# A change to a kernel

A Trainium2 kernel in raw Bass. Each change is traced through the code before it is run; then its result is given, and at the end why.

## The inputs

From the reference program:

~~~python
D_MODEL = 1024
BATCH = 1
SEQ = 128
DEPTH = 1
DEC_BATCH = 1
DEC_SEQ = 1024
PAST_LEN = 128
GRID_W = 64
CONV_WIDTH = D_MODEL // 2
MLSTM_HEADS = 4
MLSTM_DH = (D_MODEL // 2) // MLSTM_HEADS
MLSTM_W = MLSTM_HEADS * MLSTM_DH
MLSTM_CHUNK = 64
N_DIRS = 2
IN_COLS = 3 * CONV_WIDTH + 4 * MLSTM_W + 2 * N_DIRS * MLSTM_HEADS
PEER_HEADS = 8
PEER_DQ = 256
PEER_NKEYS = 128
PEER_N = PEER_NKEYS * PEER_NKEYS
PEER_TOPK = 16
PEER_BLOCK = 128
EPS = 1e-6
kernel_name = 'hymba_shortconv_bimlstm_peer_dit_step'
_drawn_inputs = setup_inputs
def setup_inputs(seed: int = 0) -> dict:
    key = jax.random.key(seed)
    ks = jax.random.split(key, 24)
    nrm = jax.random.normal
    D = D_MODEL
    f = jnp.float32
    return {
        'x_prompt': nrm(ks[0], (BATCH, SEQ, D), f),
        'x_sample': nrm(ks[1], (DEC_BATCH, DEC_SEQ, D), f),
        'state_C': 0.5 * nrm(ks[2], (DEC_BATCH, DEPTH, N_DIRS, MLSTM_HEADS, MLSTM_DH, MLSTM_DH), f),
        'state_n': 0.5 * nrm(ks[3], (DEC_BATCH, DEPTH, N_DIRS, MLSTM_HEADS, MLSTM_DH), f),
        'state_m': nrm(ks[4], (DEC_BATCH, DEPTH, N_DIRS, MLSTM_HEADS), f),
        'c': nrm(ks[5], (DEC_BATCH, D), f),
        'c_ctx': nrm(ks[6], (D,), f),
        'w_ada': 0.5 * D ** -0.5 * nrm(ks[7], (DEPTH, D, 6 * D), f),
        'b_ada': 0.01 * nrm(ks[8], (DEPTH, 6 * D), f),
        'g_norm1': 1.0 + 0.01 * nrm(ks[9], (DEPTH, D), f),
        'w_in': D ** -0.5 * nrm(ks[10], (DEPTH, D, IN_COLS), f),
        'b_igate': 0.1 * nrm(ks[11], (DEPTH, N_DIRS, MLSTM_HEADS), f),
        'b_fgate': 3.0 + 0.1 * nrm(ks[12], (DEPTH, N_DIRS, MLSTM_HEADS), f),
        'conv_w': 3.0 ** -0.5 * nrm(ks[13], (DEPTH, 3, CONV_WIDTH), f),
        'conv_b': 0.01 * nrm(ks[14], (DEPTH, CONV_WIDTH), f),
        'g_mlstm': 1.0 + 0.01 * nrm(ks[15], (DEPTH, MLSTM_HEADS, MLSTM_DH), f),
        'w_out': D ** -0.5 * nrm(ks[16], (DEPTH, D, D), f),
        'g_norm2': 1.0 + 0.01 * nrm(ks[17], (DEPTH, D), f),
        'peer_wq': D ** -0.5 * nrm(ks[18], (DEPTH, D, PEER_HEADS * PEER_DQ), f),
        'peer_k1': (PEER_DQ // 2) ** -0.5 * nrm(ks[19], (DEPTH, PEER_NKEYS, PEER_DQ // 2), f),
        'peer_k2': (PEER_DQ // 2) ** -0.5 * nrm(ks[20], (DEPTH, PEER_NKEYS, PEER_DQ // 2), f),
        'peer_u': D ** -0.5 * nrm(ks[21], (DEPTH, PEER_N, D), f),
        'peer_v': 0.3 * nrm(ks[22], (DEPTH, PEER_N, D), f),
        'g_final': 1.0 + 0.01 * nrm(ks[23], (D,), f),
    }
def setup_inputs(seed=0):
    import zlib
    import numpy as np
    out = dict(_drawn_inputs(seed))
    spreads = {}
    factors = {'state_C': 33.956,
     'state_n': 51.495,
     'state_m': 22.08,
     'g_norm1': 2.841,
     'conv_b': 44.738,
     'g_mlstm': 64.0,
     'g_norm2': 60.64,
     'g_final': 32.042}
    for name, (base, spread) in spreads.items():
        noise = np.random.default_rng([zlib.crc32(name.encode()), seed]).standard_normal(out[name].shape)
        drawn = base * np.exp(spread * noise) if base else spread * noise
        out[name] = __import__('jax').numpy.asarray(drawn.astype(out[name].dtype))
    for name, factor in factors.items():
        out[name] = (out[name] * factor).astype(out[name].dtype)
    return out
~~~

## The kernel

This version passes the check below. Parts that the changes do not touch are left out, as marked.

~~~python
from contextlib import ExitStack
import concourse.bass as bass
from concourse import mybir
ALU = mybir.AluOpType
ACT = mybir.ActivationFunctionType
F32 = mybir.dt.float32
U32 = mybir.dt.uint32
X = mybir.AxisListType.X
P = 128
D = 1024
KC = D // P
NT = 9
TOK = NT * P
BANK = 512
HEADS = 4
# ... lines 16 to 19 left out
KEYS = 128
EPS = 1e-6
LOW = -1.0e30
DROPPED = -3.0e38
KINDS = 7
CG, XG, BG, Q, K, V, OG = range(KINDS)
GATES = 4 * HEADS
THIRDS = 3
THIRD = TOK // THIRDS
NEG_U_PARTS = ((0, 0, P + BANK), (32, P + BANK, TOK))
DECAY_PARTS = ((64, 0, P + BANK), (96, P + BANK, TOK))
TIME_ROWS = (0, 32, 64, 96)
def carry_wait(nc, t, engine):
    spot = t["carry"]
    if engine == "act":
        nc.scalar.copy(spot[:, 0:1], t["ident"][:, 0:1])
    elif engine == "pool":
# ... lines 37 to 42 stand in the diff
    FULL, MODS = 2, 3
    ROWS = 3 * 32 + 2
    HALF = KC // 2
    with ExitStack() as own:
        def sb(name, shape):
            return own.enter_context(nc.sbuf_tensor(name, shape, F32))
        def psum(name, shape):
# ... lines 50 to 55 stand in the diff
        xt, square, st = sb("xt", [P, NT, D]), sb("square", [P, D]), sb("st", [P, NT, 4])
        g1, gain, shift = sb("g1", [P, KC]), sb("gain", [P, KC, 2]), sb("shift", [P, KC, 2])
        diag = sb("rstd_diag", [P, NT, P])
        ps_mod, ps_col = [psum(f"ps_mod{j}", [P, BANK]) for j in range(MODS)], psum("ps_col", [P, FIRST, P])
        ps = [psum(f"psn{j}", [P, KC, P]) for j in range(FULL)]
        cond_in, bias_in, g1_in = sem("cond_in"), sem("bias_in"), sem("g1_in")
# ... lines 62 to 68 stand in the diff
        mod_out = sem("mod_out")
        def condition(i):
            return min(i, 1)
        def place(i, k):
            return hT[:, k, i * P:(i + 1) * P]
        with nc.Block() as block:
            @block.sync
            def _(sp):
                sp.dma_start(cond[:], t["cond"]).then_inc(cond_in, 16)
                def load_piece(j):
                    if j >= SLOTS:
                        sp.wait_ge(piece_used, j - SLOTS + 1)
                    sp.dma_start(wada[:, j % SLOTS], t["w_ada"][j]).then_inc(piece_in[j % SLOTS], 16)
                def load_x(i):
                    sp.dma_start(xt[:, i], t["x"][i]).then_inc(x_in[i], 16)
                load_piece(0)
                load_piece(1)
                sp.dma_start(g1[:], t["g_norm1"]).then_inc(g1_in, 16)
                load_x(0)
                sp.wait_ge(mod_zeroed, 1)
                b_rows = t["b_ada"].rearrange("(j q n) -> q j n", q=4, n=P)
                for q in range(4):
                    sp.dma_start(mod[32 * q:32 * q + 2], b_rows[q].partition_broadcast(2)).then_inc(bias_in, 16)
                load_piece(2)
                load_x(1)
                load_piece(3)
                for i in range(2, NT):
                    load_x(i)
                for tensor, name in zip(gates, ("w_gate", "b_gate", "m0")):
# ... lines 98 to 103 stand in the diff
                    sp.dma_start(mod_rows[q], mod[32 * q:32 * q + 2]).then_inc(mod_out, 16)
                sp.wait_ge(mod_out, 64)
            @block.gpsimd
            def _(pool):
                nc.gpsimd.memset(mod[:], 0.0).then_inc(mod_zeroed, 1)
                nc.gpsimd.memset(ident[:], 1.0)
                pool.drain()
                nc.gpsimd.affine_select(out=ident[:], in_=ident[:], compare_op=ALU.is_equal, fill=0.0,
                                        base=0, pattern=[[-1, P]], channel_multiplier=1).then_inc(started, 1)
            @block.scalar
            def _(act):
                act.wait_ge(cond_in, 16)
                nc.scalar.activation(silu[:], cond[:], ACT.Silu).then_inc(silu_done, 1)
                def root(i):
                    act.wait_ge(meansq, i + 1)
                    nc.scalar.activation(st[:, i, 2:3], st[:, i, 1:2], ACT.Sqrt).then_inc(rooted, 1)
                def evict_low(i):
                    act.wait_ge(turned, i + 1)
                    c = condition(i)
                    for k in range(HALF):
                        last = nc.scalar.activation(place(i, k), ps[i % FULL][:, k], ACT.Identity,
                                                    bias=shift[:, k, c:c + 1], scale=gain[:, k, c:c + 1])
                    last.then_inc(low_evicted, 1)
# ... lines 127 to 129 left out
                for i in range(NT):
                    evict_low(i)
                    if i + 3 < NT:
                        root(i + 3)
            @block.tensor
            def _(pe):
                def multiply(j):
                    pe.wait_ge(piece_in[j % SLOTS], 16 * (j // SLOTS) + 16)
                    if j >= MODS:
                        pe.wait_ge(biased, j - MODS + 1)
                    for k in range(KC):
                        for q in range(4):
                            last = nc.tensor.matmul(ps_mod[j % MODS][32 * q:32 * q + 2, 0:P], silu[:, k, :],
# ... lines 143 to 145 left out
                def turn(i):
                    pe.wait_ge(scaled, i + 1)
                    if i >= FULL:
                        pe.wait_ge(low_evicted, i - FULL + 1)
                        pe.wait_ge(high_evicted, i - FULL + 1)
                    for k in range(KC):
                        last = nc.tensor.matmul(ps[i % FULL][:, k], xt[:, i, k * P:(k + 1) * P], diag[:, i],
                                                start=True, stop=True)
                    last.then_inc(turned, 1)
                pe.wait_ge(ps_zeroed, MODS)
                pe.wait_ge(silu_done, 1)
                multiply(0)
                multiply(1)
                turn(0)
                multiply(2)
                turn(1)
                multiply(3)
                for j in range(FIRST):
                    pe.wait_ge(biased, j + 1)
                    last = nc.tensor.transpose(ps_col[:, j, 0:ROWS], mod[0:ROWS, j, :], ident[0:ROWS, 0:ROWS])
                last.then_inc(columns_done, 1)
# ... lines 167 to 174 stand in the diff
                    dve.wait_ge(piece_used, j + 1)
                    nc.vector.tensor_tensor(mod[0:ROWS, j, :], ps_mod[j % MODS][0:ROWS, 0:P], mod[0:ROWS, j, :],
                                            ALU.add).then_inc(biased, 1)
                def scale(i):
                    dve.wait_ge(x_in[i], 16)
                    nc.vector.tensor_tensor_reduce(out=square[:], in0=xt[:, i], in1=xt[:, i], scale=1.0,
                                                   scalar=0.0, op0=ALU.mult, op1=ALU.add, accum_out=st[:, i, 0:1])
                    dve.drain()
                    nc.vector.tensor_scalar(st[:, i, 1:2], st[:, i, 0:1], 1.0 / D, EPS, ALU.mult,
                                            ALU.add).then_inc(meansq, 1)
                    dve.wait_ge(rooted, i + 1)
                    nc.vector.reciprocal(st[:, i, 3:4], st[:, i, 2:3])
                    dve.drain()
                    nc.vector.tensor_scalar(diag[:, i], ident[:], st[:, i, 3:4], None,
                                            ALU.mult).then_inc(scaled, 1)
                def evict_high(i):
                    dve.wait_ge(turned, i + 1)
                    c = condition(i)
                    for k in range(HALF, KC):
                        last = nc.vector.tensor_scalar(place(i, k), ps[i % FULL][:, k], gain[:, k, c:c + 1],
                                                       shift[:, k, c:c + 1], ALU.mult, ALU.add)
                    last.then_inc(high_evicted, 1)
                for j in range(MODS):
                    nc.vector.memset(ps_mod[j][:, 0:P], 0.0).then_inc(ps_zeroed, 1)
# ... lines 199 to 202 left out
                scale(0)
                scale(1)
                bias(2)
                bias(3)
                scale(2)
                dve.wait_ge(g1_in, 16)
                dve.wait_ge(columns_done, 1)
                for j in range(2):
                    ks = slice(4 * j, 4 * j + 4)
                    column = ps_col[:, j, :].rearrange("p (q r) -> p q r", r=32)[:, :, 0:2]
                    nc.vector.tensor_copy(shift[:, ks], column)
                for j in range(2):
                    ks = slice(4 * j, 4 * j + 4)
                    column = ps_col[:, 2 + j, :].rearrange("p (q r) -> p q r", r=32)[:, :, 0:2]
                    nc.vector.scalar_tensor_tensor(out=gain[:, ks], in0=column, scalar=1.0,
                                                   in1=g1[:, ks].unsqueeze(2).to_broadcast([P, 4, 2]),
# ... lines 219 to 224 stand in the diff
                        scale(i + 3)
                    if i:
                        bias(i + 3)
def mod_vector(t, cond, v):
    return t["mod"][cond, v * D:(v + 1) * D].partition_broadcast(P)
def context_stage(nc, ctx, t, ident, hT, gates, s, room, cx, og0, cg0):
    W = DH + 1
    HD = HEADS * DH
    NL = NT - 1
    ORDER = (3, 2, 1, 0)
    wg, gb, m0 = gates
    w, qT, kT, vT = s["w"], s["qT"], s["kT"], s["vT"]
    times, cols, masks, select = s["times"], s["cols"], s["masks"], s["select"]
    conv, gm = s["conv"], s["gm"]
    h2 = s["ch2"]
    with ExitStack() as own:
        def sb(name, shape, dt=F32):
            return own.enter_context(nc.sbuf_tensor(name, shape, dt))
        def psum(name, shape):
            return own.enter_context(nc.psum_tensor(name, shape, F32))
        def sem(name):
            return ctx.enter_context(nc.semaphore(name))
# ... lines 247 to 255 left out
        chunks = lambda a: a.rearrange("h (c n) -> h c n", c=NT)
        chunks_of = lambda a: a.rearrange("h (c n) -> h c n", n=P)
        cp = room[:, 11 * TOK:11 * TOK + KINDS * HD].rearrange("p (i h n) -> p i h n", i=KINDS, h=HEADS)
        ktok, sT, hsum = (sb(n, [P, HEADS, P])[:] for n in ("ctx_ktok", "ctx_sT", "ctx_hsum"))
        vtok = sb("ctx_vtok", [P, HEADS, W])[:]
        seen = vT[:].rearrange("p (d h n) -> p d h n", d=2, h=HEADS)
        kw = kT[:].rearrange("p (d h n) -> p d h n", d=2, h=HEADS)
        h2T = sb("ctx_h2T", [P, KC, P])
        cat = h2T[:]
        new, tmp = sb("new", [P, 2, HEADS, W]), sb("ctx_tmp", [P, HEADS, P])
        ends, newm = sb("ends", [HEADS, 3, NT]), sb("newm", [HEADS, 2])
        den, st = sb("ctx_den", [P, 2, HEADS]), sb("ctx_st", [P, 4])
        qs, sc = sb("ctx_qs", [P, 2, 2, P]), sb("ctx_sc", [P, 2, KEYS])
        keys = sb("ctx_keys", [P, 2, KEYS])
        val, ind = sb("ctx_val", [P, 2, TOPK]), sb("ctx_ind", [P, 2, TOPK], U32)
        work = sb("ctx_work", [P, 2 * TOPK * TOPK])
        cand, cand2 = work[:, 0:TOPK * TOPK], work[:, TOPK * TOPK:]
        sc2 = work[:, TOPK * TOPK:].rearrange("p (s k) -> p s k", s=2)
        onehot = work[:].rearrange("p (k j) -> p k j", j=TOPK)
        best, pos = sb("ctx_best", [P, TOPK]), sb("ctx_pos", [P, TOPK], U32)
        where, picked = sb("ctx_where", [P, 2, TOPK], U32), sb("ctx_picked", [P, 2, TOPK])
# ... lines 277 to 283 stand in the diff
        pp = [psum(f"ctx_pp{j}", [P, 2 * BANK]) for j in range(2)]
        def heads(b):
            return four[:, b].rearrange("p (h n) -> p h n", h=HEADS)
        def wide(b):
            return four[:, b:b + 2, 0:2 * W].rearrange("p b (h n) -> p b h n", h=2)
# ... lines 289 to 296 stand in the diff
        sides_done, sides_taken = sem("c_sides_done"), sem("c_sides_taken")
        spread, argued, exped = sem("c_spread"), sem("c_argued"), sem("c_exped")
        weighted, ready = sem("c_weighted"), sem("c_ready")
        kv_done, kv_taken, num_done, num_taken = sem("c_kv_done"), sem("c_kv_taken"), sem("c_num_done"), sem("c_num_taken")
        h_meansq, h_rooted, h_ready, h_turned = sem("c_h_meansq"), sem("c_h_rooted"), sem("c_h_ready"), sem("c_h_turned")
        cat_ready, mixed, mix_read = sem("c_cat_ready"), sem("c_mixed"), sem("c_mix_read")
        meansq, rooted, normed, turned, h2T_ready = (sem(n) for n in ("c_meansq", "c_rooted", "c_normed", "c_turned",
                                                                     "c_h2T_ready"))
        wq_in, q_done, q_copied = t["piece_in"], sem("c_q_done"), sem("c_q_copied")
        WQ_BASE = 3 * 16
        s_done, s_copied, sc_read = sem("c_s_done"), sem("c_s_copied"), sem("c_sc_read")
        chosen, softened = sem("c_chosen"), sem("c_softened")
        first_done, first_taken = sem("c_first_done"), sem("c_first_taken")
        state_out = sem("c_state_out")
        late, late_in = t["late"], t["x_in"][0]
        with nc.Block() as block:
            @block.sync
            def _(sp):
                for n, h in enumerate(ORDER):
# ... lines 316 to 323 stand in the diff
                        sp.dma_start(h2[:], t["g_norm2"].partition_broadcast(P)).then_inc(vec_in, 16)
                sp.wait_ge(g_args, 2)
                sp.dma_start(t["new_m"], newm[:]).then_inc(state_out, 16)
                sp.wait_ge(g_turned, 1)
                for a in range(2):
                    sp.dma_start(wo[:, :, a * BANK:(a + 1) * BANK],
                                 t["w_out"][:, :, a * BANK:(a + 1) * BANK]).then_inc(wo_in, 16)
                for vector, v in ((gain, 4), (gate1, 2), (shift, 3)):
                    sp.dma_start(vector, mod_vector(t, 0, v)).then_inc(vec_in, 16)
                sp.dma_start(x1, t["x"][0]).then_inc(vec_in, 16)
                for d in range(2):
                    sp.wait_ge(kv_taken, d + 1)
                    sp.dma_start(t["new_C"][d].rearrange("h k v -> k h v"), new[:, d, :, 0:DH]).then_inc(state_out, 16)
                    for h in range(HEADS):
                        sp.dma_start(t["new_n"][d, h], new[:, d, h, DH:W]).then_inc(state_out, 16)
                sp.wait_ge(mixed, 1)
                for h in range(PH):
# ... lines 341 to 352 left out
            def _(pool):
# ... lines 354 to 359 left out
                nc.gpsimd.affine_select(out=masks[:, 0], in_=masks[:, 0], compare_op=ALU.is_ge, fill=0.0,
                                        base=0, pattern=[[1, P]], channel_multiplier=-1)
                nc.gpsimd.affine_select(out=masks[:, 1], in_=masks[:, 1], compare_op=ALU.is_ge, fill=0.0,
                                        base=0, pattern=[[-1, P]], channel_multiplier=1)
                for at in TIME_ROWS:
                    pool.drain()
                    nc.gpsimd.affine_select(out=select[at:at + HEADS], in_=select[at:at + HEADS],
                                            compare_op=ALU.is_equal, fill=0.0, base=0,
                                            pattern=[[-1, HEADS], [0, P]], channel_multiplier=1)
                pool.drain()
                nc.gpsimd.memset(t["junk"][:, 0:1], 1.0).then_inc(consts, 1)
                pool.wait_ge(state_out, 16 * 12)
                pool.wait_ge(chosen, 1)
                for k in range(cx["early"]):
                    nc.gpsimd.indirect_dma_start(
                        out=cx["ring"][k], out_offset=None, in_=t["uv_rows"],
                        in_offset=bass.IndirectOffsetOnAxis(ap=expert[:, 0, k:k + 1], axis=0),
# ... lines 377 to 390 stand in the diff
                        rows = slice(32 * j, 32 * j + GATES)
                        for kind in range(4):
                            first = 32 * j + HEADS * kind
                            last = nc.tensor.matmul(four[32 * kind:32 * kind + HEADS, j, 0:THIRD],
                                                    ident[rows, first:first + HEADS], raw[rows], start=True, stop=True)
                    last.then_inc(g_proj, 1)
# ... lines 397 to 409 stand in the diff
                    pe.wait_ge(head_taken, HEADS)
                    for b, kind in ((0, K), (1, V)):
                        for h in range(HEADS):
                            last = nc.tensor.transpose(heads(b)[:, h], cp[:, kind, h], ident[:])
                        last.then_inc(sides_done, 1)
                    for h in range(HEADS):
                        last = nc.tensor.matmul(heads(2)[:, h], cp[:, K, h], cp[:, Q, h], start=True, stop=True)
                    last.then_inc(sides_done, 1)
                def project_half(n, kind, half):
                    if n >= 2:
                        pe.wait_ge(first_taken, n - 1)
                    a, b = half * BANK, (half + 1) * BANK
                    for k in range(KC):
                        last = nc.tensor.matmul(pp[n % 2][:, a:b], w[:, kind, k, :], hT[:, k, P + a:P + b],
                                                start=(k == 0), stop=(k == KC - 1))
                    last.then_inc(first_done, 1)
                def project_first(n, kind):
                    for half in range(2):
                        project_half(n, kind, half)
# ... lines 429 to 445 left out
                for d in range(2):
                    for kind, src in enumerate((gmb, em)):
                        for c in range(NT):
                            at = ((d * 2 + kind) * NT + c) * HEADS
# ... lines 450 to 474 left out
                for a in range(2):
                    for k in range(KC):
                        last = nc.tensor.matmul(four[:, a], cat[:, k, :], wo[:, k, a * BANK:(a + 1) * BANK],
# ... lines 478 to 481 left out
                for k in range(KC):
                    last = nc.tensor.transpose(four[:, 2 + k // 4, (k % 4) * P:(k % 4 + 1) * P],
                                               h2[:, k * P:(k + 1) * P], ident[:])
                last.then_inc(turned, 1)
                def query(h):
# ... lines 487 to 489 left out
                    for half in range(2):
                        for k in range(KC):
                            last = nc.tensor.matmul(four[:, h % 2, half * P:(half + 1) * P],
# ... lines 493 to 495 left out
                def score(h):
# ... lines 497 to 499 left out
                    for half in range(2):
                        last = nc.tensor.matmul(four[:, 2 + h % 2, half * P:(half + 1) * P], qs[:, h % 2, half, :],
# ... lines 502 to 519 left out
            def _(act):
# ... lines 521 to 526 left out
                def take_head(n):
                    h = ORDER[n]
                    act.wait_ge(kind_used, (n + 1) * KINDS)
                    src = pp[n % 2][:, 0:KINDS * P].rearrange("p (i n) -> p i n", i=KINDS)
                    nc.scalar.copy(cp[:, 0:3, h, :], src[:, 0:3])
                    nc.scalar.activation(cp[:, Q, h, :], src[:, Q], ACT.Copy, scale=float(DH) ** -0.5)
                    nc.scalar.copy(cp[:, K:OG + 1, h, :], src[:, K:OG + 1]).then_inc(head_taken, 1)
# ... lines 534 to 549 left out
                by_kind = ps_cols[:, 0:16 * NT].rearrange("p (a b n) -> p a b n", a=2, b=2)
# ... lines 551 to 566 left out
                nc.scalar.copy(h2T[:], four[:, 2:4].rearrange("p b (k n) -> p (b k) n", n=P)).then_inc(h2T_ready, 1)
                def take_query(h):
# ... lines 569 to 571 left out
                    nc.scalar.copy(qs[:, h % 2], four[:, h % 2, 0:2 * P].rearrange("p (s n) -> p s n", s=2))\
                        .then_inc(q_copied, 1)
                def take_scores(h):
# ... lines 575 to 577 left out
                    nc.scalar.copy(sc[:], four[:, 2 + h % 2, 0:2 * P].rearrange("p (s n) -> p s n", s=2))\
# ... lines 579 to 584 left out
                for h in range(PH):
                    if h + 1 < PH:
                        take_query(h + 1)
                    take_scores(h)
                    if h == 0:
                        act.wait_ge(first_done, 2)
                        nc.scalar.copy(vT[:], pp[0][:]).then_inc(first_taken, 1)
                    if h == 4:
                        act.wait_ge(first_done, 4)
                        nc.scalar.copy(kT[:], pp[1][:]).then_inc(first_taken, 1)
                    if h == 6:
                        act.wait_ge(q_done, 5)
                        act.wait_ge(first_done, 6)
                        nc.scalar.activation(og0, pp[0][:], ACT.Sigmoid).then_inc(first_taken, 1)
                    if h:
                        soften(h - 1)
                act.wait_ge(first_done, 8)
                nc.scalar.copy(cg0, pp[1][:]).then_inc(first_taken, 1)
                soften(PH - 1)
                act.wait_ge(first_done, 10)
# ... lines 605 to 620 stand in the diff
                    last = nc.vector.tensor_scalar(out.rearrange("h (j n) -> h j n", j=THIRDS),
                                                   four[at:at + HEADS, 0:THIRDS, 0:THIRD], gb[at:at + HEADS, :], None,
                                                   ALU.add)
                    if n == 3:
                        dve.drain()
                        nc.vector.memset(t["carry"][:, 2:3], 0.0).then_inc(g_forget, 1)
                last.then_inc(gp_taken, 1)
                dve.wait_ge(g_log, 1)
                for d in range(2):
                    nc.vector.scalar_tensor_tensor(out=gf[d], in0=gf[d], scalar=0.0, in1=lg[d], op0=ALU.min,
                                                   op1=ALU.subtract)
                dve.drain()
                for d in range(2):
                    run = (lambda a: a) if d == 0 else (lambda a: a[:, ::-1])
                    end = P - 1 if d == 0 else 0
                    nc.vector.tensor_tensor_scan(out=run(bsum), data0=keep, data1=run(gf[d]), initial=0.0,
                                                 op0=ALU.mult, op1=ALU.add)
# ... lines 638 to 646 left out
                    first = 1 if d == 0 else NT - 1
# ... lines 648 to 651 left out
                    src = slice(1, NT - 1) if d == 0 else slice(NT - 1, 1, -1)
                    dst = slice(2, NT) if d == 0 else slice(NT - 2, 0, -1)
# ... lines 654 to 656 left out
                    before = ends[:, 2, :].unsqueeze(2).to_broadcast([HEADS, NT, P])
# ... lines 658 to 669 left out
                dve.wait_ge(head_taken, HEADS)
# ... lines 671 to 743 left out
                nc.vector.tensor_tensor(h2[:], four[:, 0:2].rearrange("p b n -> p (b n)"), gate1, ALU.mult)\
# ... lines 745 to 815 left out
BODY = ["ktok", "og", "vtok", "s", "u0", "a0", "cg", "kv0", "xg", "num0", "k", "a1", "u1", "bg", "kv1", "q",
        "num1", "v", "hT"]
# ... lines 818 to 834 left out
def mixer_stage(nc, ctx, t, ident, hT, s, cx, wo, gfin, wo_in):
    W = DH + 1
    NL = NT - 1
# ... lines 838 to 841 left out
    with ExitStack() as own:
        def sb(name, shape):
            return own.enter_context(nc.sbuf_tensor(name, shape, F32))
        def sem(name):
            return ctx.enter_context(nc.semaphore(name))
        w, qT, kT, vT = s["w"], s["qT"], s["kT"], s["vT"]
# ... lines 848 to 863 left out
        region = [cx["banks"][:, 3 * r * BANK:3 * (r + 1) * BANK] for r in range(2)]
        mix0 = region[1][:, 0:2 * BANK]
        cat0 = s["cat0"]
        cat0_ready, gfin_in = t["started"], t["x_in"][2]
        w_in = s["w_in"]
# ... lines 869 to 895 left out
        def wide_at(name, c):
            return reg(name)[:, (c // 3) * BANK + (c % 3) * W:(c // 3) * BANK + (c % 3 + 1) * W]
        with nc.Block() as block:
            @block.sync
            def _(sp):
                def load_w(h, name):
                    sp.dma_start(w[:, PROJ[name]], t["w_in"][h, PROJ[name]]).then_inc(w_in[PROJ[name]], 16)
# ... lines 903 to 911 left out
                for h in range(HEADS):
                    for name in BODY:
# ... lines 914 to 917 left out
                        if name == "bg" and h == HEADS - 1:
                            sp.wait_ge(jobs_done, job_done(h, "bg"))
                            for a in range(2):
                                sp.dma_start(wo[:, :, a * BANK:(a + 1) * BANK],
                                             t["w_out"][:, :, a * BANK:(a + 1) * BANK]).then_inc(wo_in[a], 16)
                            sp.dma_start(gfin, t["g_final"].partition_broadcast(P)).then_inc(gfin_in, 16)
                        if name in ("bg", "hT"):
                            store_mixed(h, int(name == "hT"), name)
# ... lines 926 to 957 left out
            def _(pe):
                def project(name, head, free_at):
                    pe.wait_ge(w_in[PROJ[name]], 16 * (HEADS + head))
                    pe.wait_ge(free[free_at[0]], free_at[1])
                    for k in range(KC):
                        for a, b in ((0, BANK), (BANK, NL * P)):
                            last = nc.tensor.matmul(reg(name)[:, a:b], w[:, PROJ[name], k, :], hT[:, k, P + a:P + b],
                                                    start=(k == 0), stop=(k == KC - 1))
                    last.then_inc(jobs_done, 1)
                def mix_first(a, ks):
                    for k in ks:
                        nc.tensor.matmul(mix0[:, a * BANK:(a + 1) * BANK], cat0[:, k, :],
                                         wo[:, k, a * BANK:(a + 1) * BANK], start=(k == 0),
                                         stop=(k == 2 * HEADS - 1))
                def body(h):
# ... lines 973 to 985 left out
                    turn("ktok", kT)
# ... lines 987 to 991 left out
                    for c in range(NL):
                        last = nc.tensor.matmul(tiles("s")[:, c], kT[:, c * P:(c + 1) * P], qT[:, c * P:(c + 1) * P],
# ... lines 994 to 1042 left out
                    take("hT")
                    for c in range(NL):
                        last = nc.tensor.transpose(tiles("hT")[:, c], hsum[:, c, :], ident[:])
# ... lines 1046 to 1057 left out
            def _(act):
                EVICT = {"q": (qT, float(DH) ** -0.5), "k": (kT, 1.0), "v": (vT, 1.0)}
# ... lines 1060 to 1125 left out
            def _(dve):
# ... lines 1127 to 1159 left out
                def body(h):
                    def weights(d):
# ... lines 1162 to 1168 left out
                        nc.vector.tensor_tensor(qa, qa, by_tile(qT[:]), ALU.mult)
# ... lines 1170 to 1239 left out
                    dve.wait_ge(jobs_done, job_done(h, "hT"))
                    last = nc.vector.scalar_tensor_tensor(out=cat0[:, HEADS + h, :], in0=toks("hT")[:, 0:P],
# ... lines 1242 to 1246 left out
                    nc.vector.scalar_tensor_tensor(out=mixed_rows(h, 1), in0=toks("hT"), scalar=gm[:, h:h + 1],
                                                   in1=og, op0=ALU.mult, op1=ALU.mult)\
                        .then_inc(free[region_of("hT")], 1)
                for h in range(HEADS):
                    body(h)
def peer_stage(nc, ctx, t, ident, room, cx, wo, gfin, wo_in):
    NL = NT - 1
# ... lines 1254 to 1264 left out
    with ExitStack() as own:
        def sb(name, shape, dt=F32):
            return own.enter_context(nc.sbuf_tensor(name, shape, dt))
        def psum(name, shape):
            return own.enter_context(nc.psum_tensor(name, shape, F32))
        def sem(name):
            return ctx.enter_context(nc.semaphore(name))
# ... lines 1272 to 1299 left out
        banks = cx["banks"]
        acc = [banks[:, 0:2 * BANK], cx["acc"]]
        ps_q, ps_s = (banks[:, b * BANK:b * BANK + 2 * P].rearrange("p (s n) -> p s n", s=2) for b in (2, 5))
        mix = banks[:, 3 * BANK:5 * BANK]
# ... lines 1304 to 1318 left out
        with nc.Block() as block:
            @block.sync
            def _(sp):
# ... lines 1322 to 1343 left out
                sp.wait_ge(y_out, 16 * NT)
# ... lines 1345 to 1370 left out
            def _(pe):
# ... lines 1372 to 1387 left out
                def mix_quarter(n, quarter):
# ... lines 1389 to 1392 left out
                    for k in range(part * KC // 2, (part + 1) * KC // 2):
                        last = nc.tensor.matmul(mix[:, a * BANK:(a + 1) * BANK], cat[:, k, :],
                                                wo[:, k, a * BANK:(a + 1) * BANK], start=(k == 0),
# ... lines 1396 to 1409 left out
                for i in range(NL):
                    for h in range(PH):
# ... lines 1412 to 1416 left out
                        for k in range(UNIT):
# ... lines 1418 to 1420 left out
                            for a in range(2):
                                last = nc.tensor.matmul(acc[i % 2][:, a * BANK:(a + 1) * BANK], diag[:, k % DIAG, :],
                                                        uv[:, k % RING, D + a * BANK:D + (a + 1) * BANK],
# ... lines 1424 to 1647 left out
                                if g == MODULATE_AFTER:
                                    modulate(i + 1, gain[:], shift[:])
                finish_sums(NL)
                finish_squares(NL)
                finish_norm(NL)
def build(nc, t):
    with ExitStack() as ctx:
        def sb(name, shape):
            return ctx.enter_context(nc.sbuf_tensor(name, shape, F32))
        ident = sb("ident", [P, P])
        t["junk"], t["tock"], t["carry"] = sb("junk", [P, 8]), sb("tock", [P, 2]), sb("carry", [P, 3])
        t["ident"] = ident
        started = t["started"] = ctx.enter_context(nc.semaphore("started"))
        place = sb("hT_then_w_out", [P, KC * TOK])
        hT = place[:].rearrange("p (k n) -> p k n", k=KC)
        wo = place[:, 0:KC * D].rearrange("p (k n) -> p k n", k=KC)
# ... lines 1664 to 1669 stand in the diff
            def shared(name, shape, dt=F32):
                return early.enter_context(nc.sbuf_tensor(name, shape, dt))
            room = shared("room", [P, 16 * D])[:]
            rows = room.rearrange("p (r n) -> p r n", n=D)
            cx = {"ring": [rows[:, r] for r in (8, 9, 13, 14, 4, 5, 6, 7)], "slots": 8, "early": 4, "spare": [rows[:, r] for r in (0, 1, 2, 3, 10, 11, 12)],
                 "v_expert": rows[:, 15, 0:P].bitcast(U32),
                 "wt": rows[:, 15, P:2 * P],
                 "rows_in": [ctx.enter_context(nc.semaphore(f"c_rows_in{j}")) for j in range(8)],
                 "read": ctx.enter_context(nc.semaphore("c_read"))}
# ... lines 1679 to 1687 stand in the diff
                                    ("cex", [P, PH, TOPK]), ("cz", [P, PH])):
                    s[name] = both.enter_context(nc.sbuf_tensor(name, shape, F32))
                s["cat0"] = both.enter_context(nc.sbuf_tensor("cat0", [P, KC, P], F32))
                s["cexpert"] = both.enter_context(nc.sbuf_tensor("cexpert", [P, 2, PH * TOPK], U32))
                context_stage(nc, ctx, t, ident, hT, gates, s, room, cx, *cx["spare"][0:2])
                cx["acc"] = early.enter_context(nc.psum_tensor("acc", [P, D], F32))
                cx["banks"] = early.enter_context(nc.psum_tensor("banks", [P, 6 * BANK], F32))[:]
                mixer_stage(nc, ctx, t, ident, hT, s, cx, wo, gfin, wo_in)
            peer_stage(nc, ctx, t, ident, room, cx, wo, gfin, wo_in)
def layouts(i):
    import numpy as np
    a = {k: np.asarray(v) for k, v in i.items()}
    w_in = a["w_in"][0]
    def spread(g):
        wide = np.zeros(g.shape[:-1] + (32,), g.dtype)
        wide[..., :HEADS] = g
        return wide.reshape(g.shape[:-2] + (P,))
    out = {
        "x": np.concatenate([a["x_prompt"].reshape(1, P, D), a["x_sample"].reshape(NT - 1, P, D)]),
        "cond": np.stack([a["c_ctx"], a["c"][0]]).reshape(2, KC, P).transpose(2, 1, 0),
        "w_ada": a["w_ada"][0].reshape(KC, P, 12, 512).transpose(2, 1, 0, 3),
        "b_ada": a["b_ada"][0],
        "g_norm1": a["g_norm1"][0].reshape(KC, P).T, "g_norm2": a["g_norm2"][0], "g_final": a["g_final"],
        "w_in": w_in[:, :3584].reshape(KC, P, KINDS, HEADS, P)[:, :, [1, 2, 0, 3, 4, 5, 6]].transpose(3, 2, 1, 0, 4),
        "w_gate": w_in[:, 3584:].reshape(KC, P, GATES).transpose(1, 0, 2),
# ... lines 1713 to 1723 left out
OUTS = {"y": (NT, P, D), "new_C": (2, HEADS, DH, DH), "new_n": (2, HEADS, DH, 1), "new_m": (HEADS, 2)}
SCRATCH = {"mod": (2, 6 * D), "cat": (NT - 1, P, 2 * HEADS, P), "x1c": (P, D)}
def kernel(**inputs):
# ... lines 1727 to 1730 left out
    t = {k: nc.dram_tensor(f"in_{k}", a.shape, F32, kind="ExternalInput").ap() for k, a in arrays.items()}
    t.update({k: nc.dram_tensor(f"out_{k}", s, F32, kind="ExternalOutput").ap() for k, s in OUTS.items()})
# ... lines 1733 to 1737 left out
    return (y[0].reshape(1, P, D), y[1:].reshape(1, (NT - 1) * P, D),
            r["out_new_C"].reshape(1, 1, 2, HEADS, DH, DH), r["out_new_n"].reshape(1, 1, 2, HEADS, DH),
            r["out_new_m"].T.reshape(1, 1, 2, HEADS))
~~~

## The check

Each version is built for the chip and then run in the instruction-level simulator with its race detector on. The run must end, and the outputs must be finite and agree with the reference within bounds. A version can fail by a data race, a semaphore race, a deadlock, NaN or inf, wrong values, a read of memory that it has not written, or a refusal by the build. The simulator fills memory that was never written with NaN and refuses most reads of bytes that still belong to an earlier tile.

## Change 1, to the kernel above

~~~diff
--- before.py
+++ after.py
@@ -37,6 +37,11 @@
         return nc.gpsimd.tensor_tensor(spot[:, 1:2], t["ident"][:, 0:1], t["ident"][:, 0:1], ALU.add)
     else:
         nc.vector.memset(spot[:, 2:3], 0.0)
+EARLY_KINDS = 3
+def conv_weights(t):
+    return t["w_place"][:].rearrange("p (i k n) -> p i k n", i=KINDS, k=KC)
+def gate_sum_rows(bank):
+    return bank[:, 0:THIRD]
 def modulation_stage(nc, ctx, t, ident, hT, room, gates, g_in, started):
     PIECES, SLOTS = 12, 4
     FIRST = 2 * D // BANK
@@ -50,6 +55,7 @@
             return own.enter_context(nc.psum_tensor(name, shape, F32))
         def sem(name):
             return ctx.enter_context(nc.semaphore(name))
+        w = conv_weights(t)
         wada = room.rearrange("p (s k n) -> p s k n", s=SLOTS, k=KC)
         cond, silu = sb("cond", [P, KC, 2]), sb("silu", [P, KC, 2])
         mod = sb("mod", [P, PIECES, P])
@@ -62,7 +68,8 @@
         piece_in = t["piece_in"] = [sem(f"piece_in{j}") for j in range(SLOTS)]
         x_in = t["x_in"] = [sem(f"x_in{i}") for i in range(NT)]
         mod_zeroed, ps_zeroed, silu_done = sem("mod_zeroed"), sem("ps_zeroed"), sem("silu_done")
-        t["ps_zeroed"] = ps_zeroed
+        gate_sums = gate_sum_rows(ps_col[:].rearrange("p j n -> p (j n)"))
+        first_kinds = ps[0][:].rearrange("p k n -> p (k n)")
         piece_used, biased, columns_done = sem("piece_used"), sem("biased"), sem("columns_done")
         gain_ready, meansq, rooted, scaled = sem("gain_ready"), sem("meansq"), sem("rooted"), sem("scaled")
         turned, low_evicted, high_evicted = sem("turned"), sem("low_evicted"), sem("high_evicted")
@@ -98,6 +105,8 @@
                     sp.dma_start(tensor[:], t[name]).then_inc(g_in, 16)
                 for j in range(FIRST, PIECES):
                     load_piece(j)
+                for kind in range(KINDS):
+                    sp.dma_start(w[:, kind], t["w_in"][HEADS - 1, kind]).then_inc(t["w_loaded"][kind], 16)
                 sp.wait_ge(biased, PIECES)
                 mod_rows = t["mod"].rearrange("c (j q n) -> q c j n", q=4, n=P)
                 for q in range(4):
@@ -167,8 +176,24 @@
                 for i in range(FULL, NT):
                     turn(i)
                     multiply(i + FIRST - FULL)
+                pe.wait_ge(g_in, 48)
+                pe.wait_ge(ps_zeroed, MODS + 1)
+                pe.wait_ge(low_evicted, NT)
+                pe.wait_ge(high_evicted, NT)
+                for k in range(KC):
+                    for j in range(THIRDS):
+                        last = nc.tensor.matmul(gate_sums[32 * j:32 * j + GATES], gates[0][:, k, :],
+                                                hT[:, k, j * THIRD:(j + 1) * THIRD], start=(k == 0),
+                                                stop=(k == KC - 1))
+                last.then_inc(t["g_raw"], 1)
                 for j in range(NT + FIRST - FULL, PIECES):
                     multiply(j)
+                for kind in range(EARLY_KINDS):
+                    pe.wait_ge(t["w_loaded"][kind], 16)
+                    for k in range(KC):
+                        last = nc.tensor.matmul(first_kinds[:, kind * P:(kind + 1) * P], w[:, kind, k, :],
+                                                hT[:, k, 0:P], start=(k == 0), stop=(k == KC - 1))
+                    last.then_inc(t["kind_used"], 1)
             @block.vector
             def _(dve):
                 def bias(j):
@@ -219,6 +244,7 @@
                                                    op0=ALU.add, op1=ALU.mult)
                 dve.drain()
                 nc.vector.memset(t["carry"][:, 2:3], 0.0).then_inc(gain_ready, 1)
+                nc.vector.memset(gate_sums, 0.0).then_inc(ps_zeroed, 1)
                 for i in range(NT):
                     evict_high(i)
                     if i + 3 < NT:
@@ -277,7 +303,7 @@
         iota, neg_best = sb("ctx_iota", [P, TOPK]), sb("ctx_neg_best", [P, 1])
         ex, z, expert = s["cex"], s["cz"], s["cexpert"]
         four = psum("ctx_four", [P, 4, BANK])
-        gate_sums = four[:, 3, 0:THIRD]
+        gate_sums = gate_sum_rows(four[:, 3])
         raw = tmp[:].rearrange("p h n -> p (h n)")[:, 0:THIRD]
         RAW_ROWS = 32 * (THIRDS - 1) + GATES
         ps_cols = four[:, 3]
@@ -289,8 +315,8 @@
         def pairs(a):
             return a.rearrange("p (b h) n -> p b h n", b=2)
         w_in = s["w_in"]
-        kind_used, head_taken = sem("c_kind_used"), sem("c_head_taken")
-        g_raw, g_kept, sums_zeroed = sem("g_raw"), sem("g_kept"), t["ps_zeroed"]
+        kind_used, head_taken = t["kind_used"], sem("c_head_taken")
+        g_raw, g_kept = t["g_raw"], sem("g_kept")
         g_proj, g_forget, g_log, g_args = sem("g_proj"), sem("g_forget"), sem("g_log"), sem("g_args")
         g_exp, g_turned, cols_ready, gp_taken = sem("g_exp"), sem("g_turned"), sem("cols_ready"), sem("gp_taken")
         consts, small_in, wo_in, vec_in = sem("c_consts"), sem("c_small_in"), sem("c_wo_in"), sem("c_vec_in")
@@ -316,8 +342,9 @@
                     for kind in range(KINDS):
                         if n:
                             sp.wait_ge(kind_used, (n - 1) * KINDS + kind + 1)
-                        sp.dma_start(w[:, kind], t["w_in"][h, kind]).then_inc(w_in[kind], 16)
-                    if n == 0:
+                            sp.dma_start(w[:, kind], t["w_in"][h, kind]).then_inc(w_in[kind], 16)
+                        if (n, kind) != (1, EARLY_KINDS - 1):
+                            continue
                         sp.dma_start(conv[:], t["conv"]).then_inc(small_in, 16)
                         sp.dma_start(gm[:], t["g_mlstm"]).then_inc(small_in, 16)
                         sp.dma_start(keys[:], t["keys"]).then_inc(small_in, 16)
@@ -377,14 +404,6 @@
                     ).then_inc(cx["rows_in"][k], 16)
             @block.tensor
             def _(pe):
-                pe.wait_ge(t["g_in"], 48)
-                pe.wait_ge(sums_zeroed, 3 + 1)
-                for k in range(KC):
-                    for j in range(THIRDS):
-                        last = nc.tensor.matmul(gate_sums[32 * j:32 * j + GATES], wg[:, k, :],
-                                                hT[:, k, j * THIRD:(j + 1) * THIRD], start=(k == 0),
-                                                stop=(k == KC - 1))
-                last.then_inc(g_raw, 1)
                 def spread_gates():
                     pe.wait_ge(g_kept, 1)
                     for j in range(THIRDS):
@@ -397,13 +416,13 @@
                 for n in range(HEADS):
                     if n >= 2:
                         pe.wait_ge(head_taken, n - 1)
-                    for kind in range(KINDS):
+                    for kind in range(0 if n else EARLY_KINDS, KINDS):
                         pe.wait_ge(w_in[kind], 16 * n + 16)
                         for k in range(KC):
                             last = nc.tensor.matmul(pp[n % 2][:, kind * P:(kind + 1) * P], w[:, kind, k, :],
                                                     hT[:, k, 0:P], start=(k == 0), stop=(k == KC - 1))
                         last.then_inc(kind_used, 1)
-                        if (n, kind) == (0, 0):
+                        if (n, kind) == (0, EARLY_KINDS):
                             spread_gates()
                 def sides():
                     pe.wait_ge(gp_taken, 1)
@@ -605,16 +624,14 @@
                 nc.scalar.activation(qT[:], pp[0][:], ACT.Copy, scale=float(DH) ** -0.5).then_inc(first_taken, 1)
             @block.vector
             def _(dve):
-                nc.vector.memset(gate_sums, 0.0).then_inc(sums_zeroed, 1)
+                dve.wait_ge(g_raw, 1)
+                nc.vector.tensor_copy(raw[0:RAW_ROWS], gate_sums[0:RAW_ROWS]).then_inc(g_kept, 1)
                 nc.vector.memset(keep, 1.0)
                 nc.vector.memset(low, 0.0)
                 nc.vector.memset(ends[:], 0.0)
                 dve.drain()
                 nc.vector.memset(chunks(keep)[:, :, 0:1], 0.0)
                 nc.vector.memset(chunks(low)[:, :, 0:1], LOW)
-                dve.wait_ge(t["g_in"], 48)
-                dve.wait_ge(g_raw, 1)
-                nc.vector.tensor_copy(raw[0:RAW_ROWS], gate_sums[0:RAW_ROWS]).then_inc(g_kept, 1)
                 dve.wait_ge(g_proj, 1)
                 for n, out in ((2, gf[0]), (3, gf[1]), (0, gi[0]), (1, gi[1])):
                     at = 32 * n
@@ -1664,6 +1681,9 @@
         gfin = place[:, KC * D:(KC + 1) * D]
         wo_in = [ctx.enter_context(nc.semaphore(f"wo_in{a}")) for a in range(2)]
         NL = NT - 1
+        t["w_loaded"] = [ctx.enter_context(nc.semaphore(f"w_in{k}")) for k in range(KINDS)]
+        t["kind_used"] = ctx.enter_context(nc.semaphore("c_kind_used"))
+        t["g_raw"] = ctx.enter_context(nc.semaphore("g_raw"))
         t["late"] = {name: sb(f"late_{name}", [P, D]) for name in ("gate1", "gain", "shift", "next_x")}
         t["g_in"] = ctx.enter_context(nc.semaphore("g_in"))
         with ExitStack() as early:
@@ -1679,9 +1699,10 @@
             with ExitStack() as both:
                 gates = [both.enter_context(nc.sbuf_tensor(name, shape, F32))
                          for name, shape in (("wg", [P, KC, GATES]), ("gb", [P, 1]), ("m0", [HEADS, 2]))]
+                t["w_place"] = both.enter_context(nc.sbuf_tensor("w", [P, KINDS * KC * P], F32))
                 modulation_stage(nc, ctx, t, ident, hT, room, gates, t["g_in"], started)
-                s = {"w_in": [ctx.enter_context(nc.semaphore(f"w_in{k}")) for k in range(KINDS)]}
-                for name, shape in (("w", [P, KINDS, KC, P]), ("qT", [P, NL * P]), ("kT", [P, NL * P]),
+                s = {"w_in": t["w_loaded"], "w": conv_weights(t)}
+                for name, shape in (("qT", [P, NL * P]), ("kT", [P, NL * P]),
                                     ("vT", [P, NL * P]), ("times", [P, 2, P + BANK]),
                                     ("cols", [P, 2, 2, NT, HEADS]), ("masks", [P, 2, P]), ("select", [P, HEADS, P]),
                                     ("conv", [P, HEADS, 4]), ("gm", [P, HEADS]), ("ch2", [P, D]),
~~~

### Trace

1. The diff, hunk by hunk.
 - New helpers: `conv_weights` views `t["w_place"]` as [P, 7, 8, 128]; `gate_sum_rows` takes 384 columns; `EARLY_KINDS = 3`.
 - Modulation names `w`, `gate_sums` (on `ps_col`) and `first_kinds` (on `ps[0]`).
 - Modulation SP loads seven kinds of head `HEADS - 1`, raising `w_loaded[kind]`.
 - Modulation PE gains the gate sums and kinds 0 to 2; modulation DVE gains a memset with a fourth `ps_zeroed`.
 - Context takes `kind_used` and `g_raw` from `t`; its SP drops the n = 0 loads and moves the small loads to (1, 2).
 - Context PE drops the gate sums and starts n = 0 at kind 3, with `spread_gates` at (0, 3).
 - Context DVE copies `gate_sums` first; its memset and the `g_in` wait go.
 - `build` moves three semaphore sets and allocates `w` before modulation.

2. PSUM placement: does `four[:, 3]` name the bytes of `ps_col`, and `pp[0]` those of `ps[0]`? Modulation opens `ps_mod` ×3 (1 bank each, 0 to 2), `ps_col` (4·128 fp32 = 2 KiB, bank 3), `ps[0]` (1024 fp32, banks 4 and 5) and `ps[1]` (6 and 7). Context opens `four` (banks 0 to 3), `pp[0]` (4 and 5) and `pp[1]` (6 and 7). Both fill all eight banks in that order, so with in-order allocation the bytes coincide: the sums at bank 3, offset 0, and the kinds at bank 4. The reads are under another name than the writes. The data are written and not overwritten between; whether a raw tensor that was closed counts as an earlier owner is not shown. This remains as a residual risk.

3. Memset and PE in bank 3. DVE order: `tensor_copy` of `shift`, `scalar_tensor_tensor` reading `ps_col`, `dve.drain()`, the carry memset, then `nc.vector.memset(gate_sums, 0.0).then_inc(ps_zeroed, 1)`. The last PE write to `ps_col` ended before `columns_done`, which DVE awaited. PE then waits `ps_zeroed` at 3 + 1 = 4, and all four increments come from DVE, so the earlier wait of 3 is met only by the three `ps_mod` memsets. No access is left unordered in that bank.

4. Gate matmuls. Outputs are [16, 384] at partitions 0, 32 and 64, 1536 bytes of one bank. `start` on k = 0 clears bits per quadrant, by the Trainium skill's PSUM page, so the three interleaved groups are in different quadrants and do not disturb each other. Rows 16 to 31 and 48 to 63 hold the memset zeros, so the copy of 80 rows (`RAW_ROWS` = 64 + 16) reads written data. The operands: `gates[0]` is covered by `g_in` ≥ 48 (three loads of 16), and `hT` by `low_evicted` and `high_evicted` ≥ 9.

5. Could PE's wait for nine evictions lock with DVE? The PE loop i = 2..8 runs `turn(i)` and `multiply(i + 2)`, so j = 4..10 are done before the wait. DVE at i = 7 does `bias(10)`, needing `piece_used` 11, given by multiply(10). It then runs `evict_high(8)`, needing `turned` 9, already issued. Only then comes `bias(11)`, which needs multiply(11), after the gate sums. ACT's `evict_low(8)` needs `turned` 9 alone. The cycle does not exist.

6. SP in modulation: piece 11 waits `piece_used` ≥ 8, reached inside the PE loop. The seven weight loads follow with no wait, into `w`, a fresh place that nothing else uses. Then comes `biased` ≥ 12, which needs multiply(11) only, not the weights. PE waits `w_loaded[kind]` ≥ 16 before each of kinds 0 to 2. Nothing blocks.

7. `first_kinds` against the evictions: turn(8) wrote `ps[0]`, since 8 % 2 = 0. ACT reads bank 4 and DVE bank 5 of it, and PE has waited both counts at 9 before it reaches the kinds. Kinds 0..2 fill columns 0 to 383 of bank 4. In context, kind 3 writes columns 384 to 511 with `start` on k = 0, which clears bits and not data, so the finished sums stay.

8. `kind_used` counts: 3 in modulation, 4 in context for n = 0, total 7; 14, 21 and 28 after. SP at n = 1 waits 1..7 for kinds 0..6, and at n = 3 waits 15..21. ACT waits `(n + 1) * KINDS` = 7, 14, 21, 28. All increments are PE's. `w_in[kind]` reaches 16 in modulation and 32, 48, 64 after, and the context wait `16 * n + 16` matches for every n; the mixer's `16 * (HEADS + head)` begins at 64, whose printed wording is untouched. Reloads into `w[:, kind]` follow the PE read through `kind_used`. `ORDER[0]` is 3 = `HEADS - 1`, the head loaded early.

9. Small loads at (1, 2): `continue` skips every other pair, so they run once, after `kind_used` ≥ 3, already met by modulation. Their order and counts on `small_in` and `vec_in` do not change. No producer of the first three kinds needs them.

10. Removed waits. DVE's `g_in` wait covered `gb` and `m0`; now `g_raw` comes from PE after its own `g_in` ≥ 48, so the order carries over. `spread_gates` still waits `g_kept` before reading `raw` and before writing banks 0 to 2. Those banks were last read in modulation by DVE's `bias`, earlier in the same queue than the copy that raises `g_kept`. Bank 3 is read by DVE while PE writes bank 4, different banks. The `keep` and `low` memsets keep their drain before the chunk memsets.

11. Names and shapes. `s["w"]` is now an access pattern, and every printed use indexes it as `w[:, kind]` or `w[:, kind, k, :]`, which fits. `t["w_loaded"]` does not hide the DRAM `t["w_in"]`. Each semaphore name is made once.

12. Space during modulation, per partition. Own: 64 + 64 + 6144 + 36864 + 4096 + 144 + 32 + 64 + 64 + 4608 = 52144. With `place` 36864, `room` 65536, `late` 16384, `ident` and small ones about 564, gates 524 and `w` 28672 the sum is about 200,700 bytes. The usable space is about 208 KiB, about 12 KiB clear. In context the set of tensors is the same.

13. Weighing. No printed line leaves a race, a lock or a wrong count. The riskiest new access is the DVE copy from `gate_sums` in `four[:, 3]`, bytes written as `ps_col`; `dve.wait_ge(g_raw, 1)` and the equal bank layout close it. The leftover doubt is a refusal over ownership of those bytes. The forecast is a pass.

Verdict before the run: it passes the check (chance of passing: 77 in 100).

### Result

The version read memory that it had not written, or went out of bounds.

~~~text
RuntimeError: Attempt to read data for psum tensor ctx_four (id: 7) accessed memory that's potentially conflicting with
  - ps_col (line 55, 
~~~

## Trying a fix

Step 2 named it: the refused read is of `ctx_four` (id 7), the listed owner `ps_col` (line 55); the message is cut after that. `pp[0]` over `ps[0]` repeats the slip. A repair must give both stages the same PSUM tensors, released before `acc`.

~~~diff
--- before.py
+++ after.py
@@ -63,12 +63,13 @@
         g1, gain, shift = sb("g1", [P, KC]), sb("gain", [P, KC, 2]), sb("shift", [P, KC, 2])
         diag = sb("rstd_diag", [P, NT, P])
-        ps_mod, ps_col = [psum(f"ps_mod{j}", [P, BANK]) for j in range(MODS)], psum("ps_col", [P, FIRST, P])
-        ps = [psum(f"psn{j}", [P, KC, P]) for j in range(FULL)]
+        four, pp = t["four"], t["pp"]
+        ps_mod, ps_col = [four[:, j] for j in range(MODS)], four[:, MODS].rearrange("p (j n) -> p j n", n=P)
+        ps = [pp[j][:].rearrange("p (k n) -> p k n", n=P) for j in range(FULL)]
         cond_in, bias_in, g1_in = sem("cond_in"), sem("bias_in"), sem("g1_in")
         piece_in = t["piece_in"] = [sem(f"piece_in{j}") for j in range(SLOTS)]
         x_in = t["x_in"] = [sem(f"x_in{i}") for i in range(NT)]
         mod_zeroed, ps_zeroed, silu_done = sem("mod_zeroed"), sem("ps_zeroed"), sem("silu_done")
-        gate_sums = gate_sum_rows(ps_col[:].rearrange("p j n -> p (j n)"))
-        first_kinds = ps[0][:].rearrange("p k n -> p (k n)")
+        gate_sums = gate_sum_rows(four[:, MODS])
+        first_kinds = pp[0][:]
         piece_used, biased, columns_done = sem("piece_used"), sem("biased"), sem("columns_done")
         gain_ready, meansq, rooted, scaled = sem("gain_ready"), sem("meansq"), sem("rooted"), sem("scaled")
@@ -303,10 +304,10 @@
         iota, neg_best = sb("ctx_iota", [P, TOPK]), sb("ctx_neg_best", [P, 1])
         ex, z, expert = s["cex"], s["cz"], s["cexpert"]
-        four = psum("ctx_four", [P, 4, BANK])
+        four = t["four"]
         gate_sums = gate_sum_rows(four[:, 3])
         raw = tmp[:].rearrange("p h n -> p (h n)")[:, 0:THIRD]
         RAW_ROWS = 32 * (THIRDS - 1) + GATES
         ps_cols = four[:, 3]
-        pp = [psum(f"ctx_pp{j}", [P, 2 * BANK]) for j in range(2)]
+        pp = t["pp"]
         def heads(b):
             return four[:, b].rearrange("p (h n) -> p h n", h=HEADS)
@@ -1701,4 +1702,7 @@
                          for name, shape in (("wg", [P, KC, GATES]), ("gb", [P, 1]), ("m0", [HEADS, 2]))]
                 t["w_place"] = both.enter_context(nc.sbuf_tensor("w", [P, KINDS * KC * P], F32))
+                front = both.enter_context(ExitStack())
+                t["four"] = front.enter_context(nc.psum_tensor("ctx_four", [P, 4, BANK], F32))
+                t["pp"] = [front.enter_context(nc.psum_tensor(f"ctx_pp{j}", [P, 2 * BANK], F32)) for j in range(2)]
                 modulation_stage(nc, ctx, t, ident, hT, room, gates, t["g_in"], started)
                 s = {"w_in": t["w_loaded"], "w": conv_weights(t)}
@@ -1712,4 +1716,5 @@
                 s["cexpert"] = both.enter_context(nc.sbuf_tensor("cexpert", [P, 2, PH * TOPK], U32))
                 context_stage(nc, ctx, t, ident, hT, gates, s, room, cx, *cx["spare"][0:2])
+                front.close()
                 cx["acc"] = early.enter_context(nc.psum_tensor("acc", [P, D], F32))
                 cx["banks"] = early.enter_context(nc.psum_tensor("banks", [P, 6 * BANK], F32))[:]
~~~

Modulation now writes the gate sums and kinds 0 to 2 through views of `ctx_four` and `ctx_pp0`, the tensors that context reads, so no earlier owner remains. All eight banks keep their layout, and `front.close()` frees them before `acc` and `banks`. No count or SBUF total changes. The remaining risks are a left-out line that needs a tensor handle instead of a view, and a later fault that the refused read hid; both look small. Chance of passing: 85 in 100.

The patched version passed the check.

The pass confirms that the refusal was about ownership. `four` and `pp` were mended together, so the `pp` hunk is not proven alone. The banks and the order stay as they were, so the program very likely does the same as before (not run on a chip): only the check is quieted, though equal addresses no longer rest on allocation order. "A repair must" is too strong: copying to SBUF before the close could do as well (not run). Nothing of the change is given up.

## Why change 1 failed

By the check, most reads of bytes that still belong to an earlier tile are refused, even when they hold the wanted data. Before the change, the memset and the gate matmuls wrote these bytes through `four` itself, inside `context_stage`.

A chip would likely be unharmed: by the Trainium skill's PSUM page nothing resets PSUM data within a process, and `g_raw` orders the read.

The trace in hindsight. Step 2 found the risk and then left it open because "whether a raw tensor that was closed counts as an earlier owner is not shown". The check does not speak of closed tensors, but it gives the rule: the simulator "refuses most reads of bytes that still belong to an earlier tile". The diff showed the rest before the run: the memset and the matmuls that had written `four[:, 3]` in `context_stage` were removed, so the first printed access left there was a read.

Step 13 named this copy as the riskiest access but let `dve.wait_ge(g_raw, 1)` and the equal bank layout close it. Order and address do not transfer ownership. Step 7 likewise followed `first_kinds` into kind 3 by address only, without asking who owns the bytes under `pp[0]`; the patched version shares that tensor too. The lock analysis of step 5, the counts of step 8 and the sum of step 12 hold.

To carry over. In the simulator a newly opened tensor does not inherit ownership of what an earlier tensor left in the same bytes. When a change moves a producer to an earlier stage, check that the bytes the consumer reads were written through the tensor it reads, or keep one tensor open over both stages; matching addresses and a semaphore do not satisfy the simulator.
